# A change to a kernel

A Trainium2 kernel in raw Bass. Each change is traced through the code before it is run; then its result is given, and at the end why.

## The inputs

From the reference program:

~~~python
D_MODEL = 2048
BATCH = 1
SEQ = 256
DEPTH = 2
MIX_WIDTH = 2048
CONV_WIDTH = 1024
CONV_KERNEL = 31
MOBA_HEADS = 8
MOBA_HEAD_DIM = 128
MOBA_WIDTH = MOBA_HEADS * MOBA_HEAD_DIM
MOBA_BLOCK = 256
MOBA_TOPK = 3
MOBA_QCHUNK = 32
EVEN_IN = 3 * CONV_WIDTH + 4 * MOBA_WIDTH
DSA_HEADS = 16
DSA_HEAD_DIM = 128
DSA_WIDTH = DSA_HEADS * DSA_HEAD_DIM
Q_LORA = 512
KV_LORA = 256
IDX_HEADS = 16
IDX_DIM = 64
DSA_TOPK_MAX = 256
DSA_QCHUNK = 128
ODD_IN = Q_LORA + KV_LORA + IDX_DIM + IDX_HEADS + DSA_WIDTH
N_EVEN = (DEPTH + 1) // 2
N_ODD = DEPTH // 2
EPS = 1e-6
DEPTH_2 = 1
N_DN_HEADS = 8
DN_HEAD_DIM = 128
DN_WIDTH = N_DN_HEADS * DN_HEAD_DIM
N_FOURIER_GROUPS = 8
FOURIER_GROUP_DIM = 128
FOURIER_WIDTH = N_FOURIER_GROUPS * FOURIER_GROUP_DIM
CONV_WIDTH_2 = 5
CHUNK = 64
D_FF = 4 * D_MODEL
N_BRANCHES = 2
SPLIT_SIZES = (DN_WIDTH, DN_WIDTH, DN_WIDTH, DN_WIDTH, FOURIER_WIDTH, 4 * N_DN_HEADS, N_BRANCHES * D_MODEL)
IN_WIDTH = int(sum(SPLIT_SIZES))
def setup_inputs(seed=0):
    out = dict(first_inputs(seed))
    for name, value in second_inputs(seed + 1).items():
        if name != "x":
            out[name + "_2"] = value
    return out
def setup_inputs(seed=0):
    import zlib
    import numpy as np
    out = dict(_drawn_inputs(seed))
    spreads = {}
    factors = {'even_norm': 7.755,
     'even_b_glu': 8.0,
     'even_b_dw': 6.25,
     'even_conv_ln_g': 8.0,
     'even_conv_ln_b': 8.0,
     'even_b_pw': 7.255,
     'odd_norm': 4.294,
     'odd_q_norm': 5.846,
     'odd_kv_norm': 8.0,
     'odd_ik_ln_g': 5.805,
     'odd_ik_ln_b': 6.809,
     'g_mix_2': 4.341,
     'g_dn_head_2': 22.498,
     'g_mlp_2': 12.021,
     'g_final_2': 8.425}
    for name, (base, spread) in spreads.items():
        noise = np.random.default_rng([zlib.crc32(name.encode()), seed]).standard_normal(out[name].shape)
        drawn = base * np.exp(spread * noise) if base else spread * noise
        out[name] = jnp.asarray(drawn.astype(out[name].dtype))
    for name, factor in factors.items():
        out[name] = (out[name] * factor).astype(out[name].dtype)
    return out
~~~

## The kernel

This version passes the check below. Parts that the changes do not touch are left out, as marked.

~~~python
from contextlib import ExitStack
import numpy as np
import concourse.bass as bass
from concourse import mybir
F32 = mybir.dt.float32
F32R = mybir.dt.float32r
BF16 = mybir.dt.bfloat16
ALU = mybir.AluOpType
ACT = mybir.ActivationFunctionType
AX = mybir.AxisListType
P = 128
T = 256
TT = T // P
D = 2048
DC = D // P
EPS = 1e-6
CW = 1024
TAPS = 31
HE, DH = 8, 128
HO = 16
QL, KVL = 512, 256
IH, ID = 16, 64
TOPK = 64
HN = 8
NT = 5
FG = 8
DFF = 8192
LEVELS = 7
UK, UN = 4, 256
SLOTS = 4
GROUP = 2
ROWS = {}
def _rows():
    at = 0
    for name, n in (("even_norm", 16), ("odd_norm", 16), ("g_mix_2", 16), ("g_mlp_2", 16), ("g_final_2", 16),
                    ("even_b_glu", 16), ("even_b_dw", 8), ("even_conv_ln_g", 8), ("even_conv_ln_b", 8),
                    ("even_b_pw", 8), ("even_w_dw", 248), ("odd_q_norm", 4), ("odd_kv_norm", 2), ("g_dn_head_2", 1),
                    ("conv_w_2", 120), ("ik_g", 1), ("ik_b", 1), ("final_norm", 16)):
        ROWS[name] = at
        at += n
    return at
N_ROWS = _rows()
N_PACKS = -(-N_ROWS // P)
ZB = 56
Z_AVAL, Z_AGT, Z_AGATE, Z_Q, Z_K, Z_V, Z_BGATE = (8 * n for n in range(7))
Z_OGATE, Z_QLAT, Z_CQ, Z_CKV, Z_IQ = 0, 16, 48, 52, 16
Z_DQ, Z_DK, Z_DV, Z_DZ, Z_F, Z_DN, Z_DFT = 0, 8, 16, 24, 32, 40, 40
LINEARS = (("even_w_in", 112), ("even_w_pw", 8), ("even_w_out", 32), ("odd_w_in", 20), ("odd_w_iq", 4), ("odd_gate", 24),
           ("odd_w_qb", 8), ("odd_w_uk", 4), ("odd_w_uv", 4), ("odd_w_out", 32), ("w_in_2", 80),
           ("gates", 64), ("mix", 32), ("w_o_2", 32), ("mlp", 256))
UNIT0 = {}
_at = 0
for _name, _n in LINEARS:
    UNIT0[_name] = _at
    _at += _n
UNITS = _at
GROUPS = (("even_w_in", 28), ("even_w_pw", 4), ("even_w_out", 8), ("odd_w_in", 5), ("odd_w_iq", 4), ("odd_gate", 6),
          ("odd_w_qb", 8), ("odd_w_uk", 16), ("odd_w_uv", 8), ("odd_w_out", 8), ("w_in_2", 20),
          ("gates", 16), ("mix", 16), ("w_o_2", 8), ("mlp", 160))
GROUP0 = {}
_at = 0
for _name, _n in GROUPS:
    GROUP0[_name] = _at
    _at += _n
class Steps:
    def __init__(self, sem, names, first=0):
        self.sem = sem
        self.first = first
        self.names = list(names)
        self.n = len(self.names)
        self.index = {name: i for i, name in enumerate(self.names)}
        assert len(self.index) == self.n
    def at(self, name, r=0):
        return r * self.n + (self.index[name] + 1 + self.first)
    def done(self, r):
        return r * self.n + self.first
def four1(v):
    return v.rearrange("p (n i) -> p n i", n=4)
def flat(v):
    return v.rearrange("p d c h -> p (d c h)")
NORMS = ("even_norm", "odd_norm", "final_norm", "g_mix_2", "g_mlp_2", "g_final_2")
SPLIT_ROUND = (0, 1, None, 2, 3, 4)
XB = (0, 8, 16, 24, 32, 64)
KUS = {"even_w_in": 4, "even_w_pw": 2, "even_w_out": 4, "odd_w_in": 4, "odd_gate": 4, "odd_w_iq": 1, "odd_w_qb": 1,
       "odd_w_out": 4, "w_in_2": 4, "w_o_2": 4, "mlp": 4}
A_FREE = (0, UNIT0["even_w_out"], None, UNIT0["odd_w_out"], UNIT0["mlp"])
def build(nc, t, out):
    ctx = ExitStack()
    with ctx:
        def sb(name, shape, dt=F32):
            return ctx.enter_context(nc.sbuf_tensor(name, shape, dt))
        def sem(name):
            return ctx.enter_context(nc.semaphore(name))
        opened = []
        def steps(name, names):
            return Steps(sem(name), names)
        def rounds(name, names):
            opened.append(Steps(sem(name), names, first=1))
            return opened[-1]
        raw = sb("raw", [P, SLOTS, UK * UN])
        w_hi = sb("w_hi", [P, SLOTS, UK * UN], F32R)
        w_lo = sb("w_lo", [P, SLOTS, UK * UN], F32R)
# ... lines 103 to 106 left out
        scr = sb("scr", [P, 4, 512])
# ... lines 108 to 125 left out
        lin_ps = ctx.enter_context(nc.psum_tensor("lin_ps", [P, 4, 512], F32))
        ps = ctx.enter_context(nc.psum_tensor("ps", [P, 4, 512], F32))
        raw_in = [sem(f"raw_in{s}") for s in range(SLOTS)]
        hi_done = sem("hi_done")
        lo_done = sem("lo_done")
        unit_used = sem("unit_used")
        part_done = sem("part_done")
        group_free = sem("group_free")
# ... lines 134 to 167 left out
        qb_dve = steps("qb_dve", ["hi", "lo"])
        da_act = [steps(f"da_act{w}", ["stage", "p0", "p1", "ohi"]) for w in range(2)]
        da_pe = [rounds(f"da_pe{w}", ["s", "pt", "o"]) for w in range(2)]
        da_dve = [rounds(f"da_dve{w}", ["mask", "max", "neg", "rsum", "n0", "n1", "ptc", "olo"]) for w in range(2)]
        uv_dve = steps("uv_dve", ["gate", "hi", "lo"])
        sc_pe = steps("sc_pe", ["scal", "cum"])
        sc_act = steps("sc_act", ["b0", "b1", "e", "ln", "ea", "eg", "er"])
        sc_dve = steps("sc_dve", ["a0", "a1", "neg", "abs", "pos", "sp", "nea", "g0", "g1", "gc", "rem", "ne"])
        fo_act = steps("fo_act", ["stage", "ab", "hi"])
        fo_pe = rounds("fo_pe", ["ab", "o"])
        fo_dve = rounds("fo_dve", ["lo"])
        dn_dve = [rounds(f"dn_dve{w}", [f"cv{y}{k}" for k in range(NT) for y in range(3)]
                         + ["rn", "qn", "kn", "gb", "dsub", "dmin", "mt1", "mt2", "qk", "t0", "u0", "mm0"]
                         + [y for l in range(LEVELS - 1) for y in (f"mm{l + 1}", f"t{l + 1}", f"u{l + 1}")]
                         + [f"u{LEVELS}", "vn1a", "vn1b", "vka", "vkb", "r2a", "r2b", "vn2a", "vn2b", "o", "orn",
                            "on0", "on1", "ot", "hi", "lo"]) for w in range(2)]
        dn_act = [rounds(f"dn_act{w}", ["sl0", "sl1", "sl2", "sq", "root", "tok", "dexp"] + [f"x{l}" for l in range(LEVELS)]
                         + ["s", "qs0", "qs1", "os0", "os1", "oroot", "sz"]) for w in range(2)]
        dn_pe = [steps(f"dn_pe{w}", ["l2", "tok", "gc", "gram"] + [y for l in range(LEVELS) for y in (f"x{l}", f"tu{l}")]
                       + ["y1", "s", "ks", "qs", "y2", "o", "ot"]) for w in range(2)]
        mx_act = steps("mx_act", ["siga", "sigb", "sigc", "sigd"])
        mx_dve = steps("mx_dve", ["dng", "frg", "sum", "hi", "lo"])
        ml_dve = rounds("ml_dve", ["sq", "hi", "lo"])
        gate_half = sem("gate_half")
        sw_in = sem("sw_in")
        fin_pe = sem("fin_pe")
        fin_dve = sem("fin_dve")
        e_q, e_v, e_vt = ([z[:, 8 * w + n, :] for w in range(2)] for n in range(3))
        e_s, e_pt = ([z[:, 8 * w + n:8 * w + n + 2, :] for w in range(2)] for n in (3, 5))
        o_q = [scr[:, w, :] for w in range(2)]
        o_s, o_pt = ([z[:, 4 * w + n:4 * w + n + 2, :] for w in range(2)] for n in (48, 50))
        score = z[:, 24:26, :]
        work = z[:, 26:28, :]
        relu = z[:, 28:32, :]
        iq_st = z[:, 32, :]
        small = z[:, 36:41, :]
        small_w = small.rearrange("p a b -> p (a b)")
        addm = dmask[:].rearrange("p a b -> p (a b)").rearrange("p (q k) -> p q k", q=TT)
        ikn = z[:, 33, :]
        def four(v):
            return v.rearrange("p a (c i) -> p (a c) i", c=2)
        class Way:
            def __init__(self, w, two):
# ... lines 211 to 226 left out
        BETA, GG, GC, EG, REM, ER, NEG, AA = range(8)
        dtb = sb("dtb", [P, 2, 16])
        pk = z[:, 32:35, :].rearrange("p a b -> p (a b)")
        consts = [(tri[:], t["c_tri"]), (causal[:], t["c_causal"].bitcast(BF16))]
        def pack(name, src, c0=0, w=P):
            r, done, rows = ROWS[name], 0, src.shape[0]
            while done < rows:
                k, at = divmod(r + done, P)
                n = min(rows - done, P - at)
                consts.append((pk[at:at + n, k * P + c0:k * P + c0 + w], src[done:done + n, :]))
                done += n
# ... lines 238 to 242 left out
        for name, src in (("ik_g", "odd_ik_ln_g"), ("ik_b", "odd_ik_ln_b")):
            for c0 in (0, ID):
                pack(name, t[src].rearrange("(a p) -> a p", a=1), c0, ID)
        N_CONST = len(consts)
        block = ctx.enter_context(nc.Block())
        def units(v3):
            return v3.rearrange("p (k n) -> p k n", k=UK)
        @block.sync
        def _(sp):
            def load(u, slot, src):
                if not (isinstance(u, int) and u < SLOTS):
                    sp.wait_ge(lo_done, u - SLOTS + 1)
                sp.dma_start(units(raw[:, slot]), src).then_inc(raw_in[slot], 16)
            def stream(name, u0, groups, kus, col0=0, row0=0, per=2):
                v = t[name].rearrange("(k p) n -> p k n", p=P)
                def turn(g0, base):
                    col = g0 * UN if isinstance(g0, int) else sp.snap(g0 * UN)
                    for g in range(per):
                        for q in range(kus):
                            j = g * kus + q
                            k0 = row0 + q * UK
                            load(base + j, (u0 + j) % SLOTS,
                                 v[:, k0:k0 + UK, bass.ds(col + (col0 + g * UN), UN)])
# ... lines 266 to 273 left out
            for w in range(2):
                sp.wait_ge(at_dve[w].sem, at_dve[w].at("lo", HE // 2 - 1))
            sp.dma_start(small_w.rearrange("p (k n) -> p k n", k=DC), small_cols).then_inc(sw_in, 16)
            stream("odd_w_in", UNIT0["odd_w_in"], 3, 4, per=3)
# ... lines 278 to 286 left out
            for n in range(4):
                u = UNIT0["odd_w_uv"] + n
                sp.wait_ge(lo_done, u - SLOTS + 1)
                sp.dma_start(raw[:, n].rearrange("p (h d) -> p h d", h=8), uv[:, 8 * n:8 * n + 8, :]).then_inc(raw_in[n], 16)
            stream("odd_w_out", UNIT0["odd_w_out"], 8, 4)
            for w in range(2):
# ... lines 293 to 323 left out
        def _(pool):
            def lo(u, slot, first=False):
                pool.wait_ge(hi_done, u + 1)
                if not first:
                    pool.wait_ge(unit_used, u - SLOTS + 1)
                nc.gpsimd.tensor_tensor(w_lo[:, slot], raw[:, slot], w_hi[:, slot].bitcast(F32),
                                        ALU.subtract).then_inc(lo_done, 1)
# ... lines 331 to 339 left out
        def _(act):
# ... lines 341 to 350 left out
            def hi(u, slot, first=False):
                act.wait_ge(raw_in[slot], 16 * (u // SLOTS + 1))
                if not first:
                    act.wait_ge(unit_used, u - SLOTS + 1)
                nc.scalar.activation(w_hi[:, slot], raw[:, slot], ACT.Copy).then_inc(hi_done, 1)
            def his(u0, n):
                s0 = u0 % SLOTS
                assert n % SLOTS == 0
                with act.Fori(0, n // SLOTS) as i:
                    for s in range(SLOTS):
                        slot = (s0 + s) % SLOTS
                        act.wait_ge(raw_in[slot], i * 16 + 16 * ((u0 + s) // SLOTS + 1))
                        act.wait_ge(unit_used, i * SLOTS + (u0 + s - SLOTS + 1))
                        nc.scalar.activation(w_hi[:, slot], raw[:, slot], ACT.Copy).then_inc(hi_done, 1)
            def ahead(u0):
                for s in range(SLOTS):
                    hi(u0 + s, (u0 + s) % SLOTS, first=u0 == 0)
            def norm_squares(r, u0=None):
                for s in range(8):
                    if u0 and s == 6:
                        for n in range(3):
                            hi(u0 + n, (u0 + n) % SLOTS)
                    act.wait_ge(x_done, XB[r] + s + 1)
                    if s >= 2:
                        act.wait_ge(nr_pe.sem, nr_pe.at(f"sum{s - 2}", r))
                    nc.scalar.activation(scr[:, s % 2].rearrange("p (k n) -> p k n", k=2), x[:, 2 * s:2 * s + 2, :],
                                         ACT.Square).then_inc(nr_act.sem, 1)
                if u0:
                    hi(u0 + 3, (u0 + 3) % SLOTS)
                act.wait_ge(nr_pe.sem, nr_pe.at("sum7", r))
                act.wait_ge(bld, 3)
                nc.scalar.activation(scr[:, 0, 0:T], ps[:, 0, 0:T], ACT.Sqrt, bias=eps[:, 0:1],
                                     scale=1.0 / D).then_inc(nr_act.sem, 1)
            def norm_hi(r):
                for s in range(8):
                    act.wait_ge(nr_n.sem, nr_n.at(f"{s}", SPLIT_ROUND[r]))
                    if s == 0 and r:
                        act.wait_ge(unit_used, A_FREE[r])
                    nc.scalar.activation(a[:, 2 * s:2 * s + 2, 0, :],
                                         scr[:, 2 + s % 2].rearrange("p (k n) -> p k n", k=2),
                                         ACT.Copy).then_inc(nr_hi.sem, 1)
# ... lines 392 to 503 left out
            for half in range(2):
                with act.Fori(0, 4) as i:
                    for w in range(2):
                        r = i + 4 * half
                        if half == 0:
                            act.wait_ge(group_free, GROUP0["odd_w_uk"] + 16)
                        act.wait_ge(da_pe[w].sem, da_pe[w].done(r))
                        nc.scalar.mul(o_q[w].rearrange("p (k n) -> p k n", k=2), z[:, bass.ds(i * 4 + (Z_QLAT + 2 * w + 16 * half), 2), :],
                                      DH ** -0.5).then_inc(da_act[w].sem, 1)
# ... lines 513 to 517 left out
                    for w in range(2):
                        act.wait_ge(da_pe[w].sem, da_pe[w].at("o", r))
                        if half == 1:
                            act.wait_ge(unit_used, UNIT0["odd_w_uv"] + 2)
                        else:
                            act.wait_ge(unit_used, UNIT0["odd_w_uk"] + 4)
                        nc.scalar.activation(a[:, bass.ds(i * 4 + 2 * w, 2), 0, :], ps[:, 2 * w, :].rearrange("p (k n) -> p k n", k=2),
                                             ACT.Copy).then_inc(da_act[w].sem, 1)
            his(UNIT0["odd_w_out"], 32)
            norm_squares(2, UNIT0["w_in_2"])
# ... lines 528 to 548 left out
            def fourier(g, units):
                act.wait_ge(group_free, GROUP0["w_in_2"] + 4)
                act.wait_ge(table_in, 64)
                act.wait_ge(fo_pe.sem, fo_pe.done(g))
                nc.scalar.copy(z[:, 46, :], z[:, bass.ds(g + Z_F, 1), :].rearrange("p a n -> p (a n)")).then_inc(fo_act.sem, 1)
                act.wait_ge(fo_pe.sem, fo_pe.at("ab", g))
                nc.scalar.activation(z[:, 48:50, :], ps[:, 2, :].rearrange("p (a n) -> p a n", a=2), ACT.Copy).then_inc(fo_act.sem, 1)
                for n in range(max(units, 3)):
                    if n == 2:
                        act.wait_ge(fo_pe.sem, fo_pe.at("o", g))
                        nc.scalar.activation(b[:, bass.ds(g + 8, 1), 0, :].rearrange("p a n -> p (a n)"), ps[:, 3, 0:T],
                                             ACT.Copy).then_inc(fo_act.sem, 1)
                    if n >= units:
                        continue
                    u, slot = UNIT0["w_in_2"] + 22 + n, (n + 2) % SLOTS
                    act.wait_ge(raw_in[slot], g * 32 + 16 * (u // SLOTS + 1))
                    act.wait_ge(unit_used, g * 8 + (u - SLOTS + 1))
                    nc.scalar.activation(w_hi[:, slot], raw[:, slot], ACT.Copy).then_inc(hi_done, 1)
            with act.Fori(0, FG - 1) as g:
                fourier(g, 8)
# ... lines 569 to 572 left out
            with act.Fori(0, HN // 2) as i:
                def fill(n):
                    u, slot = u0 + n + 2, (n + 2) % SLOTS
                    act.wait_ge(raw_in[slot], i * 64 + 16 * (u // SLOTS + 1))
                    act.wait_ge(unit_used, i * 16 + (u - SLOTS + 1))
                    nc.scalar.activation(w_hi[:, slot], raw[:, slot], ACT.Copy).then_inc(hi_done, 1)
                for w in ways:
                    own, dve_sem = dn_act[w.w], dn_dve[w.w]
# ... lines 581 to 593 left out
                for w in ways:
                    own, pe_sem = dn_act[w.w], dn_pe[w.w]
                    act.wait_ge(pe_sem.sem, pe_sem.at("tok", i))
                    nc.scalar.activation(w.tok, four1(w.y_ps), ACT.Copy).then_inc(own.sem, 1)
                fill(4)
                for w in ways:
# ... lines 600 to 603 left out
                for l in range(LEVELS):
                    for w in ways:
                        own, pe_sem = dn_act[w.w], dn_pe[w.w]
                        act.wait_ge(pe_sem.sem, pe_sem.at(f"x{l}", i))
                        nc.scalar.activation(w.x, four1(w.x_ps), ACT.Copy).then_inc(own.sem, 1)
                    fill(6 + l)
                fill(13)
                for w in ways:
                    own, pe_sem = dn_act[w.w], dn_pe[w.w]
                    act.wait_ge(pe_sem.sem, pe_sem.at("s", i))
                    nc.scalar.activation(w.x[:, 0:2, :], four1(w.y_ps)[:, 0:2, :], ACT.Copy).then_inc(own.sem, 1)
                fill(14)
                for w in ways:
# ... lines 617 to 620 left out
                                             scale=dsc[:, EG, d, 1 - d, bass.ds(i * 2 + w.w, 1)]).then_inc(own.sem, 1)
                fill(15)
                for w in ways:
                    own, dve_sem = dn_act[w.w], dn_dve[w.w]
                    act.wait_ge(dve_sem.sem, dve_sem.at("o", i))
                    for c in range(TT):
                        nc.scalar.activation(w.v_dec[:, c, :], w.u[:, c, :], ACT.Square,
                                             accum_out=w.norm[:, c:c + 1]).then_inc(own.sem, 1)
                    act.wait_ge(own.sem, own.at("os1", i))
                    nc.scalar.activation(w.norm[:, 2:4], w.norm[:, 0:2], ACT.Sqrt, bias=eps[:, 0:1],
                                         scale=1.0 / P).then_inc(own.sem, 1)
                for w in ways:
                    nc.scalar.activation(w.x[:, 0:2, :].rearrange("p a n -> p (a n)"),
                                         z[:, bass.ds(i * 2 + (Z_DZ + w.w), 1), :].rearrange("p a n -> p (a n)"),
                                         ACT.Silu).then_inc(dn_act[w.w].sem, 1)
            act.wait_ge(group_free, GROUP0["gates"] + 16)
            for n in range(4):
                gate = z[:, 8 * n:8 * n + 8, :]
                nc.scalar.activation(gate, gate, ACT.Sigmoid).then_inc(mx_act.sem, 1)
            for n in (2, 3):
                hi(UNIT0["mix"] + n, n)
            his(UNIT0["mix"] + 4, 28)
            his(UNIT0["w_o_2"], 32)
            norm_squares(4, UNIT0["mlp"])
            norm_hi(4)
            his(UNIT0["mlp"] + 4, 252)
            norm_squares(5)
        @block.vector
        def _(dve):
            nc.vector.memset(ones[:], 1.0).then_inc(bld, 1)
            nc.vector.memset(eps[:], EPS).then_inc(bld, 1)
            nc.vector.memset(one[:], 1.0).then_inc(bld, 1)
            for s in range(8):
                dve.wait_ge(tp_pe, 1 + s)
                nc.vector.tensor_copy(x[:, 2 * s:2 * s + 2, :],
                                      ps[:, 1 + s % 3, :].rearrange("p (k n) -> p k n", k=2)).then_inc(x_done, 1)
            dve.wait_ge(tp_pe, 9)
            nc.vector.tensor_copy(vec[:, 0:4 * P], ps[:, 0, :]).then_inc(tp_ev, 1)
            nc.vector.tensor_copy(vec[:, 4 * P:N_ROWS], lin_ps[:, 0, 0:N_ROWS - 4 * P]).then_inc(tp_ev, 1)
            def norm(r, last=False):
                g0 = ROWS[NORMS[r]]
                dve.wait_ge(nr_act.sem, nr_act.at("root", r))
                dve.wait_ge(x_done, XB[r] + 8)
                dve.wait_ge(tp_ev, 2)
                nc.vector.reciprocal(rstd[:], scr[:, 0, 0:T]).then_inc(nr_rs.sem, 1)
                dve.wait_ge(nr_rs.sem, nr_rs.at("rstd", r))
                R = SPLIT_ROUND[r]
                for s in range(8):
                    pair = x[:, 2 * s:2 * s + 2, :]
                    t2 = pair if R is None else scr[:, 2 + s % 2].rearrange("p (k n) -> p k n", k=2)
                    if R is not None and s >= 2:
                        dve.wait_ge(nr_lo.sem, nr_lo.at(f"{s - 2}", R))
                    for k in range(2):
                        c = 2 * s + k
                        m = nc.vector.scalar_tensor_tensor(out=t2[:, k, :], in0=x[:, c, :], scalar=vec[:, g0 + c:g0 + c + 1],
                                                           in1=rstd[:], op0=ALU.mult, op1=ALU.mult)
                    if R is None:
                        m.then_inc(x_done, 1)
                        continue
                    m.then_inc(nr_n.sem, 1)
                    if last:
                        dve.wait_ge(nr_n.sem, nr_n.at(f"{s}", R))
                        nc.vector.tensor_copy(z[:, 2 * s:2 * s + 2, :], t2).then_inc(nr_lo.sem, 1)
                    else:
                        dve.wait_ge(nr_hi.sem, nr_hi.at(f"{s}", R))
                        nc.vector.tensor_tensor(a[:, 2 * s:2 * s + 2, 1, :], t2, a[:, 2 * s:2 * s + 2, 0, :].bitcast(F32),
                                                ALU.subtract).then_inc(nr_lo.sem, 1)
            def halves(parity):
                return lin_ps[:, 2 * parity:2 * parity + 2, :].rearrange("p m (s n) -> p m n s", s=2)
            def to_z(name, n, z0, per=2, u=0, g=0):
                kus, u0, g0 = KUS[name], UNIT0[name] + u, GROUP0[name] + g
                def turn(used, zb):
                    for k in range(per):
                        dve.wait_ge(unit_used, used + (k + 1) * kus)
                        nc.vector.tensor_reduce(z[:, bass.ds(zb + 2 * k, 2), :], halves((g0 + k) % 2), AX.X,
                                                ALU.add).then_inc(group_free, 1)
                if n <= per:
                    turn(u0, z0)
                else:
                    with dve.Fori(0, n // per) as i:
                        turn(i * (per * kus) + u0, i * (2 * per) + z0)
            def to_x(name, u=0, g=0):
                u0, g0 = UNIT0[name] + u, GROUP0[name] + g
                with dve.Fori(0, 4) as i:
                    for k in range(2):
                        dve.wait_ge(unit_used, i * 8 + (u0 + 4 * (k + 1)))
                        tmp = scr[:, 2 + k].rearrange("p (m n) -> p m n", m=2)
                        nc.vector.tensor_reduce(tmp, halves((g0 + k) % 2), AX.X, ALU.add).then_inc(group_free, 1)
                        dve.wait_ge(group_free, i * 2 + (g0 + k + 1))
                        xs = x[:, bass.ds(i * 4 + 2 * k, 2), :]
                        nc.vector.tensor_tensor(xs, xs, tmp, ALU.add).then_inc(x_done, 1)
            norm(0)
            to_z("even_w_in", 8, 0)
            def even_out(g):
                dve.wait_ge(unit_used, 4 * g + 4)
                nc.vector.tensor_reduce(z[:, 2 * g:2 * g + 2, :], halves(g % 2), AX.X, ALU.add).then_inc(group_free, 1)
            with dve.Fori(0, 4) as i:
                dve.wait_ge(cv_act.sem, cv_act.at("sig1", i))
# ... lines 719 to 733 left out
                for k in range(2, TAPS):
                    if k in (6, 14, 21, 29):
                        n = (6, 14, 21, 29).index(k)
                        dve.wait_ge(unit_used, i * 16 + (32 + 4 * n + 4))
                        nc.vector.tensor_reduce(z[:, bass.ds(i * 8 + (16 + 2 * n), 2), :], halves(n % 2), AX.X, ALU.add).then_inc(group_free, 1)
                    for c in range(2):
                        dve.wait_ge(cv_dve.sem, cv_dve.at(f"tap{k - 1}{c}", i))
# ... lines 741 to 763 left out
            for s in range(4):
                dve.wait_ge(ln_act.sem, ln_act.at(f"hi{s}"))
                nc.vector.tensor_tensor(b[:, 8 + 2 * s:8 + 2 * s + 2, 1, :], z[:, Z_AGT + 2 * s:Z_AGT + 2 * s + 2, :],
                                        b[:, 8 + 2 * s:8 + 2 * s + 2, 0, :].bitcast(F32), ALU.subtract).then_inc(ln_dve.sem, 1)
            even_out(26)
            even_out(27)
            for g in range(4):
                G = GROUP0["even_w_pw"] + g
                dve.wait_ge(unit_used, UNIT0["even_w_pw"] + 2 * g + 2)
                dve.wait_ge(ln_act.sem, ln_act.at("agate"))
                if g >= 1:
                    dve.wait_ge(pw_dve.sem, pw_dve.at("lo", g - 1))
                tmp = scr[:, 0].rearrange("p (m n) -> p m n", m=2)
                nc.vector.tensor_reduce(tmp, halves(G % 2), AX.X, ALU.add).then_inc(group_free, 1)
                dve.wait_ge(group_free, G + 1)
                for k in range(2):
# ... lines 780 to 785 left out
                dve.wait_ge(pw_dve.sem, pw_dve.at("hi", g))
# ... lines 787 to 905 left out
            with dve.Fori(0, 4) as i:
                for k in range(2):
                    g = i * 2 + k
                    G = g + GROUP0["odd_w_qb"]
# ... lines 910 to 914 left out
                    dve.wait_ge(qb_dve.sem, qb_dve.at("hi", g))
# ... lines 916 to 925 left out
            for half in range(2):
# ... lines 927 to 953 left out
                for g4 in range(4):
                    g = 4 * half + g4
                    G = GROUP0["odd_w_uv"] + g
# ... lines 957 to 961 left out
                        dve.wait_ge(uv_dve.sem, uv_dve.at("lo", g - 1))
# ... lines 963 to 969 left out
                    dve.wait_ge(uv_dve.sem, uv_dve.at("hi", g))
# ... lines 971 to 1001 left out
            with dve.Fori(0, FG) as g:
                for n in range(2):
                    dve.wait_ge(unit_used, g * 8 + (UNIT0["w_in_2"] + 16 + 4 * n + 4))
                    nc.vector.tensor_reduce(z[:, bass.ds(g * 4 + 2 * n, 2), :], halves((GROUP0["w_in_2"] + n) % 2), AX.X,
                                            ALU.add).then_inc(group_free, 1)
                    if n == 0:
                        dve.wait_ge(fo_act.sem, fo_act.at("hi", g))
                        bg = b[:, bass.ds(g + 8, 1), :, :].rearrange("p a s n -> p (a s) n")
                        nc.vector.tensor_tensor(bg[:, 1, :], ps[:, 3, 0:T], bg[:, 0, :].bitcast(F32), ALU.subtract).then_inc(fo_dve.sem, 1)
            two = lambda v: v.rearrange("p (c i) -> p c i", c=2).unsqueeze(1).broadcast_to([P, 2, 2, P])
            dc = lambda v: v.rearrange("p (d c) i -> p d c i", d=2)
            idb = ident[:].unsqueeze(1).broadcast_to([P, 4, P])
            with dve.Fori(0, HN // 2) as i:
                h = [i * 2 + w.w for w in ways]
                def per(n, w):
                    return dsc[:, n, :, :, bass.ds(h[w.w], 1)].rearrange("p d c h -> p (d c) h").broadcast_to([P, 4, P])
                def col(n, d, c, w):
                    return dsc[:, n, d, c, bass.ds(h[w.w], 1)]
                def gates_out(n):
                    G = GROUP0["gates"] + n
                    dve.wait_ge(unit_used, i * 16 + (UNIT0["gates"] + 4 * n + 4))
                    place, parts = z[:, bass.ds(i * 2 + 8 * n, 2), :], halves(G % 2)
                    nc.vector.tensor_scalar(place, parts[:, :, :, 0], 0.0, None, ALU.add).then_inc(gate_half, 1)
                    dve.wait_ge(gate_half, i * 4 + (n + 1))
                    nc.vector.tensor_tensor(place, place, parts[:, :, :, 1], ALU.add).then_inc(group_free, 1)
                for w in ways:
                    own = dn_dve[w.w]
                    if w.w == 0:
                        dve.wait_ge(group_free, i * 4 + (GROUP0["w_in_2"] + 20))
                        dve.wait_ge(fo_dve.sem, fo_dve.done(FG))
                    dve.wait_ge(own.sem, own.done(i))
                    dve.wait_ge(dn_act[w.w].sem, dn_act[w.w].done(i))
                    src = [z[:, bass.ds(h[w.w] + 8 * y, 1), :].rearrange("p a n -> p (a n)") for y in range(3)]
                    dst = (w.qk_feat[:, 0, :], w.qk_feat[:, 1, :], w.v_feat)
                    tap = lambda k, y: vec[:, bass.ds(h[w.w] + (ROWS["conv_w_2"] + 24 * k + 8 * y), 1)]
                    for y in range(3):
                        nc.vector.tensor_scalar(dst[y], src[y], tap(2, y), None, ALU.mult).then_inc(own.sem, 1)
                    for n, (k, o0, i0, m) in enumerate(((0, 2, 0, T - 2), (1, 1, 0, T - 1), (3, 0, 1, T - 1), (4, 0, 2, T - 2))):
                        for y in range(3):
# ... lines 1041 to 1052 left out
                for w in ways:
                    own = dn_dve[w.w]
                    dve.wait_ge(dn_pe[w.w].sem, dn_pe[w.w].at("gc", i))
                    dve.wait_ge(own.sem, own.at("kn", i))
                    nc.vector.tensor_tensor(w.decay, four1(w.x_ps), per(GC, w), ALU.subtract).then_inc(own.sem, 1)
                    dve.wait_ge(own.sem, own.at("dsub", i))
                    nc.vector.scalar_tensor_tensor(out=w.decay, in0=w.decay, scalar=0.0, in1=dmask[:], op0=ALU.min,
# ... lines 1060 to 1074 left out
                for l in range(LEVELS):
                    if l < LEVELS - 1:
                        for w in ways:
                            dve.wait_ge(dn_pe[w.w].sem, dn_pe[w.w].at(f"x{l}", i))
                            nc.vector.tensor_tensor(dc(w.mm), dc(w.m), lmask[:, l + 1, :, :].unsqueeze(2).broadcast_to([P, 2, 2, P]),
                                                    ALU.mult).then_inc(dn_dve[w.w].sem, 1)
                    if l in (2, 6):
                        gates_out(l // 4 + 1)
                    for w in ways:
# ... lines 1084 to 1086 left out
                        if l < LEVELS - 1:
                            nc.vector.tensor_tensor(w.t, w.t, four1(w.x_ps), ALU.subtract).then_inc(own.sem, 1)
                        nc.vector.tensor_tensor(w.u, w.u, four1(w.y_ps), ALU.subtract).then_inc(own.sem, 1)
                for w in ways:
                    own = dn_dve[w.w]
# ... lines 1092 to 1116 left out
                    nc.vector.reciprocal(w.norm[:, 4:6], w.norm[:, 2:4]).then_inc(own.sem, 1)
                    dve.wait_ge(own.sem, own.at("orn", i))
                    for c in range(TT):
                        nc.vector.tensor_scalar(w.u[:, c, :], w.u[:, c, :], w.norm[:, 4 + c:5 + c], None, ALU.mult).then_inc(own.sem, 1)
                for w in ways:
                    own = dn_dve[w.w]
                    dve.wait_ge(dn_pe[w.w].sem, dn_pe[w.w].at("ot", i))
                    dve.wait_ge(dn_act[w.w].sem, dn_act[w.w].at("sz", i))
                    tmp = w.v_dec[:, 2:4, :].rearrange("p a n -> p (a n)")
                    nc.vector.scalar_tensor_tensor(out=tmp, in0=w.x_ps[:, 0:T], scalar=vec[:, ROWS["g_dn_head_2"]:ROWS["g_dn_head_2"] + 1],
                                                   in1=w.x[:, 0:2, :].rearrange("p a n -> p (a n)"), op0=ALU.mult, op1=ALU.mult).then_inc(own.sem, 1)
                    dve.wait_ge(own.sem, own.at("ot", i))
                    bh = b[:, bass.ds(h[w.w], 1), :, :].rearrange("p a s n -> p (a s) n")
                    nc.vector.tensor_copy(bh[:, 0, :], tmp).then_inc(own.sem, 1)
                    dve.wait_ge(own.sem, own.at("hi", i))
                    nc.vector.tensor_tensor(bh[:, 1, :], tmp, bh[:, 0, :].bitcast(F32), ALU.subtract).then_inc(own.sem, 1)
                gates_out(3)
            own, at = mx_dve.sem, mx_dve.at
            with dve.Fori(0, 4) as i:
                for k in range(2):
                    r = i * 2 + k
                    up, fr = (scr[:, 2 * k + n].rearrange("p (m n) -> p m n", m=2) for n in range(2))
                    for n, (v, y) in enumerate(((up, "dn"), (fr, "fr"))):
                        dve.wait_ge(unit_used, i * 8 + (UNIT0["mix"] + 4 * k + 2 * n + 2))
                        if k == 0 and n == 0:
                            dve.wait_ge(mx_act.sem, mx_act.at("sigd"))
                            dve.wait_ge(dn_dve[1].sem, dn_dve[1].done(HN // 2))
                        nc.vector.tensor_reduce(v, halves((GROUP0["mix"] + n) % 2), AX.X, ALU.add).then_inc(group_free, 1)
                        dve.wait_ge(group_free, i * 4 + (GROUP0["mix"] + 2 * k + n + 1))
                        nc.vector.tensor_tensor(v, v, z[:, bass.ds(i * 2 + (16 * k + 8 * n), 2), :], ALU.mult).then_inc(own, 1)
                    dve.wait_ge(own, at("frg", r))
                    nc.vector.tensor_tensor(fr, up, fr, ALU.add).then_inc(own, 1)
                    dve.wait_ge(own, at("sum", r))
                    aa = a[:, bass.ds(i * 4 + 2 * k, 2), :, :]
                    nc.vector.tensor_copy(aa[:, :, 0, :], fr).then_inc(own, 1)
                    dve.wait_ge(own, at("hi", r))
                    nc.vector.tensor_tensor(aa[:, :, 1, :], fr, aa[:, :, 0, :].bitcast(F32), ALU.subtract).then_inc(own, 1)
            to_x("w_o_2")
            norm(4)
            for ph in range(4):
                g0 = GROUP0["mlp"] + 16 * ph
                with dve.Fori(0, 4) as i:
                    for k in range(2):
                        r = i * 2 + (k + 8 * ph)
                        dve.wait_ge(unit_used, i * 8 + (UNIT0["mlp"] + 64 * ph + 4 * (k + 1)))
                        tmp = scr[:, 2 * k].rearrange("p (m n) -> p m n", m=2)
                        tm2 = scr[:, 2 * k + 1].rearrange("p (m n) -> p m n", m=2)
                        bb = b[:, bass.ds(i * 4 + 2 * k, 2), :, :]
                        if k == 0:
                            dve.wait_ge(ml_dve.sem, ml_dve.done(r))
                        nc.vector.tensor_reduce(tmp, halves((g0 + k) % 2), AX.X, ALU.add).then_inc(group_free, 1)
                        dve.wait_ge(group_free, i * 2 + (g0 + k + 1))
                        nc.vector.scalar_tensor_tensor(out=tm2, in0=tmp, scalar=0.0, in1=tmp, op0=ALU.max, op1=ALU.mult).then_inc(ml_dve.sem, 1)
                        dve.wait_ge(ml_dve.sem, ml_dve.at("sq", r))
                        nc.vector.tensor_copy(bb[:, :, 0, :], tm2).then_inc(ml_dve.sem, 1)
                        dve.wait_ge(ml_dve.sem, ml_dve.at("hi", r))
                        nc.vector.tensor_tensor(bb[:, :, 1, :], tm2, bb[:, :, 0, :].bitcast(F32), ALU.subtract).then_inc(ml_dve.sem, 1)
                to_x("mlp", u=64 * ph + 32, g=16 * ph + 8)
            norm(5, last=True)
# ... lines 1176 to 1179 left out
        def _(pe):
# ... lines 1181 to 1194 left out
                dst = (ps, lin_ps)[k // 4][:, 0, (k % 4) * P:(k % 4) * P + rows]
                m = nc.tensor.transpose(dst, pk[0:rows, k * P:(k + 1) * P], ident[0:rows, 0:rows])
            m.then_inc(tp_pe, 1)
            pe.wait_ge(tp_ev, 2)
            pe.wait_ge(bld, 3)
            def norm_sums(r):
                for s in range(8):
                    pe.wait_ge(nr_act.sem, nr_act.at(f"sq{s}", r))
                    for k in range(2):
                        m = nc.tensor.matmul(ps[:, 0, 0:T], ones[:], scr[:, s % 2, k * T:(k + 1) * T],
                                             start=(s == 0 and k == 0), stop=(s == 7 and k == 1))
                    m.then_inc(nr_pe.sem, 1)
            def linear(u0, g0, n, kus, src, k0=0, waits=None, per=2):
                slots = lambda j: [(u0 + j * kus + q) % SLOTS for q in range(kus)]
                def turn(u, g, w=None, first=False):
                    for j in range(per):
                        run(u + j * kus, slots(j), g + j, (g0 + j) % 2, src, k0, w if j == 0 else None, not (first and g0 == 0))
                turn(u0, g0, waits, first=True)
                if n > per:
                    with pe.Fori(1, n // per) as i:
                        turn(i * (per * kus) + u0, i * per + g0)
            def product(u, g, parity, q, n, slot, src, k0, wait, free):
                if q == 0 and free:
                    pe.wait_ge(group_free, g - 1)
                pe.wait_ge(lo_done, u + 1)
                hi = w_hi[:, slot].rearrange("p (k n) -> p k n", k=UK)
                lo = w_lo[:, slot].rearrange("p (k n) -> p k n", k=UK)
                for k in range(UK):
                    kk = k0 + q * UK + k
                    if wait:
                        wait(q * UK + k)
                    for m in range(2):
                        acc = lin_ps[:, 2 * parity + m, :]
                        nc.tensor.matmul(acc, hi[:, k, m * P:(m + 1) * P], src[:, kk].rearrange("p s n -> p (s n)"),
                                         start=(q == 0 and k == 0), stop=False)
                        last = nc.tensor.matmul(acc[:, 0:T], lo[:, k, m * P:(m + 1) * P], src[:, kk, 0, :],
                                                start=False, stop=(q == n - 1 and k == UK - 1))
                last.then_inc(unit_used, 1)
            def run(u, slots, g, parity, src, k0, wait, free):
                for q, slot in enumerate(slots):
                    product(u + q, g, parity, q, len(slots), slot, src, k0, wait, free)
            def normed(r):
                def wait(c):
                    if c % 2 == 0:
                        pe.wait_ge(nr_lo.sem, nr_lo.at(f"{c // 2}", SPLIT_ROUND[r]))
                return wait
# ... lines 1241 to 1255 left out
            def ln_ready(c):
                if c % 2 == 0:
                    pe.wait_ge(ln_dve.sem, ln_dve.at(f"lo{c // 2}"))
            linear(UNIT0["even_w_pw"], GROUP0["even_w_pw"], 4, 2, b, k0=8, waits=ln_ready, per=4)
            with pe.Fori(0, HE // 2) as i:
                for w in range(2):
# ... lines 1262 to 1282 left out
            def cat_ready(c):
                if c == 0:
                    pe.wait_ge(pw_dve.sem, pw_dve.at("lo", 3))
                if c >= 8:
                    pe.wait_ge(at_dve[c % 2].sem, at_dve[c % 2].at("lo", (c - 8) // 2))
            linear(UNIT0["even_w_out"], GROUP0["even_w_out"], 8, 4, b, waits=cat_ready)
            norm_sums(1)
# ... lines 1290 to 1319 left out
            def cq_ready(c):
                if c == 0:
                    pe.wait_ge(od_dve.sem, od_dve.at("cqlo"))
# ... lines 1323 to 1340 left out
            for n in range(4):
                u = UNIT0["odd_w_uk"] + n
                hi = w_hi[:, n].rearrange("p (k n) -> p k n", k=UK)
                lo = w_lo[:, n].rearrange("p (k n) -> p k n", k=UK)
                pe.wait_ge(lo_done, u + 1)
                for j in range(4):
                    h = 4 * n + j
                    G = GROUP0["odd_w_uk"] + h
                    pe.wait_ge(group_free, G - 1)
                    pe.wait_ge(qb_dve.sem, qb_dve.at("lo", h // 2))
                    for m in range(2):
                        acc = lin_ps[:, 2 * (G % 2) + m, :]
# ... lines 1353 to 1355 left out
            for half in range(2):
# ... lines 1357 to 1379 left out
                for n in range(2 * half, 2 * half + 2):
# ... lines 1381 to 1386 left out
                    for j in range(2):
                        G = GROUP0["odd_w_uv"] + 2 * n + j
                        pe.wait_ge(group_free, G - 1)
                        for m in range(2):
                            h = 2 * j + m
                            acc = lin_ps[:, 2 * (G % 2) + m, :]
                            for k in range(2):
                                src = a[:, 2 * (4 * (n % 2) + h) + k]
                                nc.tensor.matmul(acc, hi[:, h, k * P:(k + 1) * P], src.rearrange("p s n -> p (s n)"), start=(k == 0), stop=False)
                                last = nc.tensor.matmul(acc[:, 0:T], lo[:, h, k * P:(k + 1) * P], src[:, 0, :], start=False, stop=(k == 1))
                        last.then_inc(unit_used if j == 1 else part_done, 1)
            def o_ready(c):
                if c == 0:
                    pe.wait_ge(uv_dve.sem, uv_dve.at("lo", 7))
            linear(UNIT0["odd_w_out"], GROUP0["odd_w_out"], 8, 4, b, waits=o_ready)
            norm_sums(2)
# ... lines 1403 to 1417 left out
            def fourier(g, groups):
                def unit(n):
                    product(g * 8 + (UNIT0["w_in_2"] + 20 + n), g * 2 + (GROUP0["w_in_2"] + 5 + n // 4),
                            (GROUP0["w_in_2"] + 5 + n // 4) % 2, n % 4, 4, n % 4, a, 0, None, True)
# ... lines 1422 to 1426 left out
                pe.wait_ge(fo_act.sem, fo_act.at("ab", g))
                pe.wait_ge(fo_dve.sem, fo_dve.done(g))
                for q in range(TT):
                    for s in range(2):
# ... lines 1431 to 1438 left out
            with pe.Fori(0, HN // 2) as i:
                def fill(n):
                    g, q = n // 4, n % 4
                    product(i * 16 + (UNIT0["gates"] + n), i * 4 + (GROUP0["gates"] + g), (GROUP0["gates"] + g) % 2,
                            q, 4, q, a, 0, None, True)
                def after(w, engine, name):
                    st = (dn_act if engine == "act" else dn_dve)[w.w]
                    pe.wait_ge(st.sem, st.at(name, i))
# ... lines 1447 to 1449 left out
                for w in ways:
                    after(w, "act", "sq")
                    nc.tensor.matmul(w.x_ps, ones[:], w.sq.rearrange("p a n -> p (a n)"), start=True, stop=True).then_inc(dn_pe[w.w].sem, 1)
                fill(3)
                for w in ways:
# ... lines 1455 to 1507 left out
                    for d in range(2):
                        m = nc.tensor.matmul(blk(w.x_ps, d), w.u[:, 2 * d + 1 - d, :], w.r[:, d, :], start=True, stop=True)
                    m.then_inc(dn_pe[w.w].sem, 1)
                fill(15)
                for w in ways:
                    after(w, "dve", "vn2b")
                    after(w, "act", "qs1")
                    for c in range(TT):
                        for d in range(2):
                            m = nc.tensor.matmul(blk(w.y_ps, c), w.qk[:, 2 * d + c, :], w.v_new[:, 2 * d + c, :], start=(d == 0), stop=(d == 1))
                    m.then_inc(dn_pe[w.w].sem, 1)
                for w in ways:
                    after(w, "dve", "on1")
                    for c in range(TT):
                        m = nc.tensor.transpose(blk(w.x_ps, c), w.u[:, c, :], ident[:])
                    m.then_inc(dn_pe[w.w].sem, 1)
            u0, g0 = UNIT0["mix"], GROUP0["mix"]
            for w in range(2):
                pe.wait_ge(dn_dve[w].sem, dn_dve[w].done(HN // 2))
            pe.wait_ge(fo_dve.sem, fo_dve.done(FG))
            with pe.Fori(0, 8) as g:
                run(g * 4 + u0, [0, 1], g * 2 + g0, g0 % 2, b, 0, None, True)
                run(g * 4 + (u0 + 2), [2, 3], g * 2 + (g0 + 1), (g0 + 1) % 2, b, 8, None, True)
            def mix_ready(c):
                if c % 2 == 0:
                    pe.wait_ge(mx_dve.sem, mx_dve.at("lo", c // 2))
            linear(UNIT0["w_o_2"], GROUP0["w_o_2"], 8, 4, a, waits=mix_ready)
            norm_sums(4)
            for ph in range(4):
                def hid_ready(c):
                    if c % 2 == 0:
                        pe.wait_ge(ml_dve.sem, ml_dve.at("lo", 8 * ph + c // 2))
                linear(UNIT0["mlp"] + 64 * ph, GROUP0["mlp"] + 16 * ph, 8, 4, a, waits=normed(4) if ph == 0 else None)
                linear(UNIT0["mlp"] + 64 * ph + 32, GROUP0["mlp"] + 16 * ph + 8, 8, 4, b, waits=hid_ready)
            norm_sums(5)
            for s in range(8):
                pe.wait_ge(nr_lo.sem, nr_lo.at(f"{s}", SPLIT_ROUND[5]))
                if s >= 2:
                    pe.wait_ge(fin_dve, s - 1)
                for q in range(TT):
                    for k in range(2):
                        m = nc.tensor.transpose(ps[:, 2 + s % 2, q * T + k * P:q * T + (k + 1) * P], z[:, 2 * s + k, q * P:(q + 1) * P], ident[:])
                m.then_inc(fin_pe, 1)
def _bfloat16(v):
    return (v.astype(np.float32).view(np.uint32) >> 16).astype(np.uint16)
def _tables():
    i = np.arange(P)
# ... lines 1555 to 1577 left out
def kernel(**inputs):
# ... lines 1579 to 1582 left out
    for name, a in {**inputs, **_tables()}.items():
# ... lines 1584 to 1587 left out
        t[name] = nc.dram_tensor(f"in_{name}", a.shape, mybir.dt.from_np(a.dtype), kind="ExternalInput").ap()
    out = nc.dram_tensor("out_x", (T, D), F32, kind="ExternalOutput").ap()
# ... lines 1590 to 1593 left out
~~~

## The check

Each version is built for the chip and then run in the instruction-level simulator with its race detector on. The run must end, and the outputs must be finite and agree with the reference within bounds. A version can fail by a data race, a semaphore race, a deadlock, NaN or inf, wrong values, a read of memory that it has not written, or a refusal by the build. The simulator fills memory that was never written with NaN and refuses most reads of bytes that still belong to an earlier tile.

## Change 1, to the kernel above

~~~diff
--- before.py
+++ after.py
@@ -186,7 +186,8 @@
         dn_pe = [steps(f"dn_pe{w}", ["l2", "tok", "gc", "gram"] + [y for l in range(LEVELS) for y in (f"x{l}", f"tu{l}")]
                        + ["y1", "s", "ks", "qs", "y2", "o", "ot"]) for w in range(2)]
         mx_act = steps("mx_act", ["siga", "sigb", "sigc", "sigd"])
-        mx_dve = steps("mx_dve", ["dng", "frg", "sum", "hi", "lo"])
+        mx_dve = steps("mx_dve", ["frg", "sum"])
+        mx_hi = steps("mx_hi", ["hi"])
         ml_dve = rounds("ml_dve", ["sq", "hi", "lo"])
         gate_half = sem("gate_half")
         sw_in = sem("sw_in")
@@ -639,8 +640,15 @@
                 nc.scalar.activation(gate, gate, ACT.Sigmoid).then_inc(mx_act.sem, 1)
             for n in (2, 3):
                 hi(UNIT0["mix"] + n, n)
-            his(UNIT0["mix"] + 4, 28)
-            his(UNIT0["w_o_2"], 32)
+            with act.Fori(0, 8) as i:
+                for n in range(4):
+                    u = UNIT0["mix"] + 4 + n
+                    act.wait_ge(raw_in[n], i * 16 + 16 * (u // SLOTS + 1))
+                    act.wait_ge(unit_used, i * SLOTS + (u - SLOTS + 1))
+                    nc.scalar.activation(w_hi[:, n], raw[:, n], ACT.Copy).then_inc(hi_done, 1)
+                act.wait_ge(mx_dve.sem, mx_dve.at("sum", i))
+                nc.scalar.activation(a[:, bass.ds(i * 2, 2), 0, :], lin_ps[:, 2:4, 0:T], ACT.Copy).then_inc(mx_hi.sem, 1)
+            his(UNIT0["w_o_2"] + 4, 28)
             norm_squares(4, UNIT0["mlp"])
             norm_hi(4)
             his(UNIT0["mlp"] + 4, 252)
@@ -1135,22 +1143,22 @@
             with dve.Fori(0, 4) as i:
                 for k in range(2):
                     r = i * 2 + k
-                    up, fr = (scr[:, 2 * k + n].rearrange("p (m n) -> p m n", m=2) for n in range(2))
-                    for n, (v, y) in enumerate(((up, "dn"), (fr, "fr"))):
-                        dve.wait_ge(unit_used, i * 8 + (UNIT0["mix"] + 4 * k + 2 * n + 2))
-                        if k == 0 and n == 0:
-                            dve.wait_ge(mx_act.sem, mx_act.at("sigd"))
-                            dve.wait_ge(dn_dve[1].sem, dn_dve[1].done(HN // 2))
-                        nc.vector.tensor_reduce(v, halves((GROUP0["mix"] + n) % 2), AX.X, ALU.add).then_inc(group_free, 1)
-                        dve.wait_ge(group_free, i * 4 + (GROUP0["mix"] + 2 * k + n + 1))
-                        nc.vector.tensor_tensor(v, v, z[:, bass.ds(i * 2 + (16 * k + 8 * n), 2), :], ALU.mult).then_inc(own, 1)
+                    up = scr[:, k].rearrange("p (m n) -> p m n", m=2)
+                    g_up, g_fr = (z[:, bass.ds(i * 2 + (16 * k + 8 * n), 2), :] for n in range(2))
+                    dve.wait_ge(unit_used, i * 8 + (UNIT0["mix"] + 4 * k + 2))
+                    if k == 0:
+                        dve.wait_ge(mx_act.sem, mx_act.at("sigd"))
+                        dve.wait_ge(dn_dve[1].sem, dn_dve[1].done(HN // 2))
+                    dn, fr = lin_ps[:, 0:2, 0:T], lin_ps[:, 2:4, 0:T]
+                    nc.vector.tensor_tensor(up, dn, g_up, ALU.mult).then_inc(group_free, 1)
+                    dve.wait_ge(unit_used, i * 8 + (UNIT0["mix"] + 4 * k + 4))
+                    nc.vector.tensor_tensor(fr, fr, g_fr, ALU.mult).then_inc(own, 1)
                     dve.wait_ge(own, at("frg", r))
-                    nc.vector.tensor_tensor(fr, up, fr, ALU.add).then_inc(own, 1)
-                    dve.wait_ge(own, at("sum", r))
+                    dve.wait_ge(group_free, i * 4 + (GROUP0["mix"] + 2 * k + 1))
+                    nc.vector.tensor_tensor(fr, fr, up, ALU.add).then_inc(own, 1)
+                    dve.wait_ge(mx_hi.sem, mx_hi.at("hi", r))
                     aa = a[:, bass.ds(i * 4 + 2 * k, 2), :, :]
-                    nc.vector.tensor_copy(aa[:, :, 0, :], fr).then_inc(own, 1)
-                    dve.wait_ge(own, at("hi", r))
-                    nc.vector.tensor_tensor(aa[:, :, 1, :], fr, aa[:, :, 0, :].bitcast(F32), ALU.subtract).then_inc(own, 1)
+                    nc.vector.tensor_tensor(aa[:, :, 1, :], fr, aa[:, :, 0, :].bitcast(F32), ALU.subtract).then_inc(group_free, 1)
             to_x("w_o_2")
             norm(4)
             for ph in range(4):
@@ -1213,6 +1221,21 @@
                 if n > per:
                     with pe.Fori(1, n // per) as i:
                         turn(i * (per * kus) + u0, i * per + g0)
+            def product_256(u, g, parity, q, n, slot, src, k0):
+                if q == 0:
+                    pe.wait_ge(group_free, g - 1)
+                pe.wait_ge(lo_done, u + 1)
+                hi = w_hi[:, slot].rearrange("p (k n) -> p k n", k=UK)
+                lo = w_lo[:, slot].rearrange("p (k n) -> p k n", k=UK)
+                for k in range(UK):
+                    kk = k0 + q * UK + k
+                    for m in range(2):
+                        acc = lin_ps[:, 2 * parity + m, 0:T]
+                        wh, wl = (w[:, k, m * P:(m + 1) * P] for w in (hi, lo))
+                        nc.tensor.matmul(acc, wh, src[:, kk, 0, :], start=(q == 0 and k == 0), stop=False)
+                        nc.tensor.matmul(acc, wh, src[:, kk, 1, :], start=False, stop=False)
+                        last = nc.tensor.matmul(acc, wl, src[:, kk, 0, :], start=False, stop=(q == n - 1 and k == UK - 1))
+                last.then_inc(unit_used, 1)
             def product(u, g, parity, q, n, slot, src, k0, wait, free):
                 if q == 0 and free:
                     pe.wait_ge(group_free, g - 1)
@@ -1526,11 +1549,13 @@
                 pe.wait_ge(dn_dve[w].sem, dn_dve[w].done(HN // 2))
             pe.wait_ge(fo_dve.sem, fo_dve.done(FG))
             with pe.Fori(0, 8) as g:
-                run(g * 4 + u0, [0, 1], g * 2 + g0, g0 % 2, b, 0, None, True)
-                run(g * 4 + (u0 + 2), [2, 3], g * 2 + (g0 + 1), (g0 + 1) % 2, b, 8, None, True)
+                for q in range(2):
+                    product_256(g * 4 + (u0 + q), g * 2 + g0, g0 % 2, q, 2, q, b, 0)
+                for q in range(2):
+                    product_256(g * 4 + (u0 + 2 + q), g * 2 + (g0 + 1), (g0 + 1) % 2, q, 2, 2 + q, b, 8)
             def mix_ready(c):
                 if c % 2 == 0:
-                    pe.wait_ge(mx_dve.sem, mx_dve.at("lo", c // 2))
+                    pe.wait_ge(group_free, GROUP0["mix"] + 2 * (c // 2) + 2)
             linear(UNIT0["w_o_2"], GROUP0["w_o_2"], 8, 4, a, waits=mix_ready)
             norm_sums(4)
             for ph in range(4):
~~~

### Trace

1. Hunks in order.
 - Semaphores: `mx_dve` shrinks to `["frg", "sum"]`; a new `mx_hi` has the one name `hi`.
 - ACT: `his` over mix and w_o_2 becomes an 8-trip loop of four slot fills plus a copy from `lin_ps[:, 2:4, 0:T]` into `a[..., 0, :]`; then `his(UNIT0["w_o_2"] + 4, 28)`.
 - DVE mix loop: no more `tensor_reduce` over halves. `dn, fr = lin_ps[:, 0:2, 0:T], lin_ps[:, 2:4, 0:T]` are used directly, `fr` in place. `group_free` is raised by the `up` product and by the low-part subtract.
 - PE: a new `product_256` accumulates three matmuls into columns 0..255 of a bank.
 - PE mix loop uses `product_256`; `mix_ready` waits on `group_free`.

2. Constants. UNIT0: even_w_in 0, even_w_pw 112, even_w_out 120, odd_w_in 152, odd_w_iq 172, odd_gate 176, odd_w_qb 200, odd_w_uk 208, odd_w_uv 212, odd_w_out 216, w_in_2 248, gates 328, mix 392, w_o_2 424, mlp 456. GROUP0 by running sum: 0, 28, 32, 40, 45, 49, 55, 63, 79, 87, 95 (w_in_2), 115 (gates), 131 (mix), 147 (w_o_2), 155 (mlp).

3. `mx_dve` counting. DVE adds two per r: frg, then sum. `at("sum", r)` is 2r+2 and `at("frg", r)` is 2r+1: r=0 gives 1 and 2, r=7 gives 15 and 16. The old `at("lo", ...)` was used only by `mix_ready`, which is replaced. `mx_hi.at("hi", r)` is r+1, with one ACT increment per trip, 8 in all. The counts agree.

4. ACT slot fills. Trip i, n handles unit 396+4i+n: trip 0 is 396..399, trip 7 is 424..427. The following `his(428, 28)` covers 428..455. mix+0 and mix+1 come from elsewhere, as before. The wait for 396 is `unit_used` 393 and for 399 is 396. The fill order is unchanged, so `hi_done` still counts units in sequence.

5. Could the loop deadlock? At mix start all 131 earlier groups are freed, so `group_free` reaches 131. PE group 131 needs 130; group 132 needs 131; both pass. Group 133 (g=1) needs 132, given by the r=0 `up` product. Group 134 needs 133, given by the r=0 subtract, which waits `mx_hi` 1, which waits sum 2, which waits `unit_used` 396. ACT trip 0 must first fill 399, needing `unit_used` 396: PE reaches this from slots filled already. No cycle. At the last trip, group 145 needs 144 and group 146 needs 145, with the same pattern.

6. Operand rules. `up` reads one PSUM and one SBUF operand; `fr*g_fr` likewise; `fr+up` likewise; the subtract reads PSUM `fr` and SBUF `a`. Each has one PSUM tensor input, as the Trainium skill's PSUM page requires, and the PSUM writes are fp32. `product_256` starts with `start` on the first matmul of each bank, then accumulates onto the same 256 columns, so the two partial halves are summed there. Legal.

7. `a` as destination: the gates products read `a`. DVE waits `unit_used` 394 before the first trip, and PE is in order, so gates units through 391 have completed. That hazard is closed by `dve.wait_ge(unit_used, i * 8 + (UNIT0["mix"] + 4 * k + 2))`, followed by sum and then ACT.

8. Which bank does each product use? PE: `product_256(g * 4 + (u0 + q), g * 2 + g0, g0 % 2, ...)` with `g0 = 131`, so parity is 131 % 2 = 1, and `acc = lin_ps[:, 2 * parity + m, 0:T]` is banks 2 and 3. This is the first (dn) product, from `b` rows 0..7. The second product has parity 132 % 2 = 0: banks 0 and 1, from rows 8..15. The old DVE code agreed: `halves((GROUP0["mix"] + n) % 2)` reads indices 2:4 for n=0. The new code names `dn` as indices 0:2 and `fr` as 2:4. The names are therefore swapped against the producer.

9. Run g=0, r=0. PE finishes units 392 and 393 into indices 2,3; `unit_used` reaches 394. DVE passes its wait for 394 (and `sigd`) and issues `tensor_tensor(up, dn, g_up)`, reading indices 0,1. PE goes on to units 394 and 395, with q=0 waiting only `group_free` 131, already met, plus `lo_done`. These write indices 0,1 with `start` and accumulation. Does anything order that DVE read with those writes? `lo_done` for 394 depends on hi fills and `unit_used` 391, not on this DVE instruction. DVE waits 394, not 396. Nothing orders them. By the PSUM page, a TensorE write and a VectorE read on one bank and quadrant at once is a collision.

10. Middle trip. For r=1 (g=1), PE's units 396 and 397 write indices 2,3 after `group_free` 132, raised by the r=0 `up` product. Meanwhile DVE for r=0 multiplies and adds in place in indices 2,3, ACT reads them, and the subtract reads them; only the later increment to 133 covers that use. A second unordered pair on the same tensor. The values would also be wrong: `up` takes a partial second product times the dn gate, while `fr` takes the first product times the second gate.

11. Tail. w_o_2's first group is 147, parity 1, needing `group_free` 146, which the r=7 `up` gives. It writes indices 2,3 while r=7 still uses `fr` there: `mix_ready(0)` asks only 133. A third instance from the swap.

12. Weighing. Counts and operands hold; the bank assignment does not. Wrong values would also follow, but the unordered DVE read of indices 0,1 against PE writes at r=0 comes first and exists on every schedule, so the race detector should meet it before any output comparison. The forecast is a data race in PSUM.

Verdict before the run: it fails with a data race (chance of passing: 3 in 100).

### Result

The version failed with a data race.

~~~text
PsumBankConflict: PSUM bank conflict (core 0): PE WRITE(lin_ps) and the earlier DVE READ(lin_ps) both use PSUM bank 0, partitions 0-31, and nothing orders them: the earlier instruction is DVE instruction #1415 and engine PE is only synchronized with DVE instructions through #1414.
Prior Instruction I-6347 : DVE TensorTensor out=[dt.float32@scr_set:[[2048, 128], [1, 512]]] in=[dt.float32@lin_ps_set:[[2048, 128], [512, 2], [1, 256]], dt.float32@z_set:R[DVE_tmp_6354][[14336, 128], [1, 512]]] op=AluOpType.mult  update:S[group_free]++1
Current Instruction I-11395 :  PE Matmult wait:S[lo_done]>=R[PE_tmp_11392] out=[dt.float32@lin_ps_set:[[2048, 128], [1, 256]]] in=[dt.float32r@b_set+4096:[[8192, 128], [1, 256]], dt.float32r@w_hi_set+2048:[[4096, 128], [1, 128]]] start_tensor_calc=True stop_tensor_calc=False tile_size=(128, 128) tile_position=(0, 0) 
~~~

## Trying a fix

Step 8 found the swap and step 9 its first pair: bank 0 in the message is read by DVE's `up` product (#1415), while PE, synchronized only through #1414, starts group 132 there. DVE's `dn`/`fr` slices and ACT's copy must follow PE's parity.

~~~diff
--- before.py
+++ after.py
@@ -648,5 +648,5 @@
                     nc.scalar.activation(w_hi[:, n], raw[:, n], ACT.Copy).then_inc(hi_done, 1)
                 act.wait_ge(mx_dve.sem, mx_dve.at("sum", i))
-                nc.scalar.activation(a[:, bass.ds(i * 2, 2), 0, :], lin_ps[:, 2:4, 0:T], ACT.Copy).then_inc(mx_hi.sem, 1)
+                nc.scalar.activation(a[:, bass.ds(i * 2, 2), 0, :], lin_ps[:, 0:2, 0:T], ACT.Copy).then_inc(mx_hi.sem, 1)
             his(UNIT0["w_o_2"] + 4, 28)
             norm_squares(4, UNIT0["mlp"])
@@ -1150,5 +1150,5 @@
                         dve.wait_ge(mx_act.sem, mx_act.at("sigd"))
                         dve.wait_ge(dn_dve[1].sem, dn_dve[1].done(HN // 2))
-                    dn, fr = lin_ps[:, 0:2, 0:T], lin_ps[:, 2:4, 0:T]
+                    dn, fr = lin_ps[:, 2:4, 0:T], lin_ps[:, 0:2, 0:T]
                     nc.vector.tensor_tensor(up, dn, g_up, ALU.mult).then_inc(group_free, 1)
                     dve.wait_ge(unit_used, i * 8 + (UNIT0["mix"] + 4 * k + 4))
~~~

With r the round, group 133+2r rewrites banks 2 and 3 after `group_free` 132+2r, from the `up` product, their last reader. Group 134+2r rewrites banks 0 and 1 after 133+2r, from the subtract, which follows ACT's copy through `mx_hi`. Groups 147 and 148 fit the same pattern. No count changes. What remains is a fault in left-out lines or in values that the race hid; a pass is likely. Chance of passing: 92 in 100.

The patched version passed the check.

The run confirms the cause: with `dn` and `fr` on PE's banks the check passes; the patched version was not run on a chip. The patch cures the fault: no wait is added, nothing of the change is given up. The two hunks were not tested singly. The literals still rest on 131 being odd. Swapping PE's parities instead would put group 131 on banks that `gates_out(3)` may still read, since it waits only for `group_free` 130.

## Why change 1 failed

The rule that decides the case, from the message and the Trainium skill's PSUM page, is that two engines' accesses to one bank and quadrant must be ordered. Before the change, `halves((GROUP0["mix"] + n) % 2)` took its banks from the group's parity, and its own increment freed them. A chip would be harmed: the skill gives PSUM_COLLISION and wrong read data for overlapping accesses, and the gates would multiply the wrong products anyway.

The trace in hindsight. Step 8 decided it, by computing the parity and finding the two names swapped; step 9 followed that to the DVE read and PE write that the message gives. Step 10 is too definite in saying that `up` takes a partial second product: in the message its read comes before the first matmul of group 132, so `up` can also take what the bank held before, which is wrong too.

The first result settles the pair of step 9. The pairs of steps 10 and 11, on indices 2 and 3, were reported by no run. The patched version has neither: its `fr` lies in indices 0 and 1, and group 148 there waits for 147, the r=7 subtract.

To carry over. When a change replaces parity-computed PSUM bank indices by literals, recompute each group's parity from its base number, and check that the next writer of that same bank waits for an increment that comes after the last access to it by every other engine.
